# A change to a kernel

A Trainium2 kernel in Tile. Each change is traced through the code before it is run; then its result is given, and at the end why.

## The inputs

From the reference program:

~~~python
D_MODEL = 1024
BATCH = 1
SEQ = 128
DEPTH = 2
DEC_BATCH = 1
DEC_SEQ = 512
PAST_LEN = 128
GRID_W = 64
GROUP_W = D_MODEL // 4
HEAD_DIM = 64
DA_HEADS = GROUP_W // HEAD_DIM
DA_QK = HEAD_DIM // 2
DA_V = HEAD_DIM
MLA_HEADS = GROUP_W // HEAD_DIM
MLA_NOPE = HEAD_DIM
MLA_ROPE = HEAD_DIM // 2
MLA_V = HEAD_DIM
MLA_Q_LORA = GROUP_W
MLA_KV_LORA = GROUP_W // 2
NA_HEADS = GROUP_W // HEAD_DIM
NA_DIM = HEAD_DIM
NA_KR = 8
NA_KC = 16
CONV_CH = GROUP_W
CONV_W = 31
D_FF = 4 * D_MODEL
ROPE_BASE = 10000.0
QBLK = 128
EPS = 1e-6
N_MOD = 6
IN_SIZES = (2 * DA_HEADS * DA_QK, 2 * DA_HEADS * DA_QK, DA_HEADS * DA_V,
            MLA_Q_LORA, MLA_KV_LORA, MLA_ROPE,
            NA_HEADS * NA_DIM, NA_HEADS * NA_DIM, NA_HEADS * NA_DIM,
            2 * CONV_CH)
IN_COLS = sum(IN_SIZES)
IN_OFFSETS = tuple(int(o) for o in np.cumsum(IN_SIZES)[:-1])
MIX_OUT = DA_HEADS * DA_V + MLA_HEADS * MLA_V + NA_HEADS * NA_DIM + CONV_CH
~~~

The reference program's inputs, by name, type and shape:

~~~text
x_prompt: float32 [1, 128, 1024]
x_sample: float32 [1, 512, 1024]
c: float32 [1, 1024]
cache_da_k: float32 [1, 2, 4, 128, 64]
cache_da_v: float32 [1, 2, 4, 128, 64]
cache_mla_ckv: float32 [1, 2, 128, 128]
cache_mla_krope: float32 [1, 2, 128, 32]
cache_na_k: float32 [1, 2, 4, 128, 64]
cache_na_v: float32 [1, 2, 4, 128, 64]
c_ctx: float32 [1024]
w_mod: float32 [2, 1024, 6144]
b_mod: float32 [2, 6144]
g_norm_mix: float32 [2, 1024]
g_norm_ff: float32 [2, 1024]
w_in: float32 [2, 1024, 2464]
da_lambda_q1: float32 [2, 32]
da_lambda_k1: float32 [2, 32]
da_lambda_q2: float32 [2, 32]
da_lambda_k2: float32 [2, 32]
g_da_subln: float32 [2, 64]
g_mla_q: float32 [2, 256]
w_mla_qup: float32 [2, 256, 384]
g_mla_kv: float32 [2, 128]
w_mla_kvup: float32 [2, 128, 512]
na_rpb: float32 [2, 4, 15, 31]
conv_dw: float32 [2, 31, 256]
conv_b: float32 [2, 256]
conv_ln_g: float32 [2, 256]
conv_ln_b: float32 [2, 256]
w_out: float32 [2, 1024, 1024]
w_ff1: float32 [2, 1024, 4096]
w_ff2: float32 [2, 4096, 1024]
g_final: float32 [1024]
~~~

## The kernel

This version passes the check below. Parts that the changes do not touch are left out, as marked.

~~~python
import contextlib
import math
import numpy as np
import concourse.bass as bass
import concourse.tile as tile
from concourse import mybir
F32 = mybir.dt.float32
F32R = mybir.dt.float32r
AF = mybir.ActivationFunctionType
ALU = mybir.AluOpType
AX = mybir.AxisListType
L = 2
T = 640
# ... lines 14 to 23 left out
C_BMOD, C_GMIX, C_GFF, C_DW, C_DB = 0, 48, 56, 64, 126
C_LNG, C_LNB, C_GQ, C_GKV, C_GSUB, NCOL = 128, 130, 132, 134, 135, 136
SH1, SC1, G1, SH2, SC2, G2 = range(6)
# ... lines 27 to 33 left out
F_AT, F_SIZE = _addresses([
    ("x", 20480), ("rope", 4096), ("ident", 512), ("ones", 512), ("bones", 512), ("cols", 2 * NCOL * 4),
    ("gfin", 32), ("mods", 768), ("gs", 128), ("dwh", 248), ("lnh", 16), ("gda", 8),
    ("lam", 64), ("eps", 4), ("sm", 256), ("sq", 80),
    ("c", 8192), ("e", 12800), ("edge", 2048), ("raw", 12288), ("conv", 10960),
    ("mla", 11264), ("tmp", 6144),
# ... lines 40 to 44 left out
A_AT, A_SIZE = _addresses([("va", 6144), ("vb", 6144), ("pt", 5120), ("edge", 2048), ("cr", 512)])
B_AT, B_SIZE = _addresses([("na", 11264), ("da", 11264)])
RATE = (2700,1000,700,900,440)
MODT = 34
# ... lines 49 to 51 left out
PL = (0, 15, 22, 24, 27, 26, 34, 34, 41, 46, 59, 25, 28, 58, 63, 18, 23)
# ... lines 53 to 58 left out
BGP = (100,100,100,100,100)
# ... lines 60 to 65 left out
KINDS = ("D", "D")
# ... lines 67 to 69 left out
class Builder:
    def __init__(self, tc, sb, ps, d):
# ... lines 72 to 79 left out
        self.bg, self.credit = [], 0
# ... lines 81 to 87 left out
        self.mods = self.F("mods", 0, 2, 2, 48)
        self.gs = self.F("gs", 0, 2, 2, 8)
        self.cb = self.F("c", 0, 2, 1024)
        self.norm_at("mla", 6144)
        self.hh = self.R("h", 0, 8, T)
        self.hl = self.R("h", 20480, 8, T)
        self.chains, self.clock = [], 0
        self.banks = [g[:, 0:512] for g in self.gb] + [s[:, a:a + 512] for a in (0, 512) for s in self.sb]
        self.ring = self.banks
        self.junk = None
# ... lines 98 to 111 left out
    def F(self, name, off, *shape):
        return self._view(self.fa, F_AT[name] + off, shape)
    def R(self, name, off, *shape):
        if name in O_AT:
            return self._view(self.ot, O_AT[name] + off, shape)
        return self._view(self.ra, R_AT[name] + off, shape)
    def norm_at(self, name, off):
        self.acc, self.rn = self.F(name, off, T), self.F(name, off + 2560, T)
    def g(self):
        self.gi += 1
        return self.ring[self.gi % len(self.ring)]
# ... lines 123 to 136 left out
    def A(self, name, off, *shape):
        return self._view(self.at, A_AT[name] + off, shape)
# ... lines 139 to 143 left out
    def col(self, l, c, n=1):
        return self.F("cols", (l * NCOL + c) * 4, n)
    def mod(self, l, v, which):
        return self.mods[:, l, v, which * 8:which * 8 + 8]
# ... lines 148 to 150 left out
    def table(self, name):
        load = self.nc.scalar.preload_act_table_set(name)
        for b in self.users:
            self.after(load, b)
        self.users = [load]
# ... lines 156 to 158 left out
    def split(self, hi, lo, src, lo_eng=None):
        nc = self.nc
        nc.scalar.copy(hi, src)
        (lo_eng or nc.gpsimd).tensor_tensor(out=lo, in0=src, in1=hi.bitcast(F32), op=ALU.subtract)
    def w_raw(self, n):
        return self.F("raw", 4096 * (n % 3), 1024) if n != 3 else self.R("oa", 0, 1024)
# ... lines 165 to 169 left out
    def w_hl(self, n):
        i = self.w_slot(n)
        if i < 2:
            return self.R("w", 4096 * i, 1024), self.R("w", 8192 + 4096 * i, 1024)
# ... lines 174 to 179 left out
    def w_cut(self):
        while self.w_split < min(self.w_load, self.ng):
            n = self.w_split
            i = self.w_slot(n)
            if self.held[i] or (i > 1 and self.we is None):
# ... lines 185 to 188 left out
            for j, s in enumerate((slice(0, 512), slice(512, 1024))):
# ... lines 190 to 209 left out
    def fill(self, ns):
        self.credit = min(self.credit + ns, 2500)
        while self.bg and self.credit >= self.bg[0][0]:
            self.credit -= self.bg[0][0]
            self.next_bg()
    @contextlib.contextmanager
    def later(self, by):
        p = self.tc.cur_priority
        self.tc.cur_priority = p + by
        yield
        self.tc.cur_priority = p
    def next_bg(self):
        _, step, by = self.bg.pop(0)
        with self.later(by), (self.tc.issue_after(self.mark.ins) if self.mark and PACE else contextlib.nullcontext()):
            step()
    def chain(self, gen, name=None):
        self.chains.append([gen, 0, name])
    def tick(self, ns=0):
        self.clock += ns
        for ch in list(self.chains):
            if ch[1] <= self.clock:
                wait = next(ch[0], END)
                if wait is END:
# ... lines 233 to 236 left out
    def finish_chains(self, name=None):
        for ch in list(self.chains):
            if name in (None, ch[2]):
                for _ in ch[0]:
                    pass
                self.chains.remove(ch)
    def drain(self, left=0):
        while len(self.bg) > left:
            self.next_bg()
    def mod_load(self, l, j, slot):
        self.nc.sync.dma_start(slot, self.d["wmod"][l, j])
    def mod_dot(self, l, j, slot, v):
        self.nc.vector.tensor_tensor_reduce(
            out=self.junk, in0=slot, in1=self.cb[:, v], scale=1.0, scalar=0.0,
            op0=ALU.mult, op1=ALU.add, accum_out=self.mods[:, l, v, j:j + 1])
    def mod_bias(self, l, which):
        nc = self.nc
        for v in range(2):
            nc.vector.tensor_tensor(out=self.mod(l, v, which), in0=self.mod(l, v, which),
                                    in1=self.col(l, C_BMOD + which * 8, 8), op=ALU.add)
    def mod_gain(self, l, site):
        nc = self.nc
        which, g = (SC1, C_GMIX) if site == 0 else (SC2, C_GFF)
        for v in range(2):
            nc.vector.scalar_tensor_tensor(out=self.gs[:, site, v], in0=self.mod(l, v, which), scalar=1.0,
                                           in1=self.col(l, g, 8), op0=ALU.add, op1=ALU.mult)
    def sumsq(self, m, h, eng):
        nc = self.nc
        t0, t1 = HALF[h]
        sq = self.tmp(t1 - t0) if m else self.acc[:, t0:t1]
        nc.scalar.activation(sq, self.x[:, m, t0:t1], AF.Square)
        self.sum_add()
        if m:
            self.squares = (eng, self.acc[:, t0:t1], sq)
    def sum_add(self):
        if self.squares:
            eng, acc, sq = self.squares
            eng.tensor_tensor(out=acc, in0=acc, in1=sq, op=ALU.add)
# ... lines 275 to 298 left out
    def norm(self, l, site, h):
# ... lines 300 to 302 left out
        yield
        sh = SH1 if site == 0 else SH2
        prev = None
        def low(k, t):
            for v, a, b in self.spans(h):
                nc.vector.scalar_tensor_tensor(out=self.hl[:, k, a:b], in0=t[:, a - t0:b - t0],
                                               scalar=self.mod(l, v, sh)[:, k:k + 1],
                                               in1=self.hh[:, k, a:b].bitcast(F32), op0=ALU.add, op1=ALU.subtract)
        for k in range(8):
# ... lines 312 to 320 left out
            if k < 7:
                yield
        low(*prev)
    def resid(self, l, which, m, h, ps):
        nc = self.nc
        t0, _ = HALF[h]
        for v, a, b in self.spans(h):
            xs = self.x[:, m, a:b]
            self.mark = nc.vector.scalar_tensor_tensor(out=xs, in0=ps[:, a - t0:b - t0], scalar=self.mod(l, v, which)[:, m:m + 1],
                                           in1=xs, op0=ALU.mult, op1=ALU.add)
    def conv_g(self, c):
        return self.F("conv", 2800 * c, 700)
    def conv_y(self, c):
        return self.F("conv", 5600 + 2680 * c, 670)
# ... lines 335 to 339 left out
    def conv_cols(self, l):
        nc = self.nc
        nc.vector.tensor_scalar(out=self.F("dwh", 0, 62), in0=self.col(l, C_DW, 62), scalar1=0.5, scalar2=None, op0=ALU.mult)
        nc.vector.tensor_scalar(out=self.F("lnh", 0, 4), in0=self.col(l, C_LNG, 4), scalar1=0.5, scalar2=None, op0=ALU.mult)
    def conv_taps(self, l, c):
# ... lines 345 to 347 left out
        def first():
            nc.vector.tensor_scalar(out=y, in0=g[:, 0:670], scalar1=dwh[:, c, 0:1],
                                    scalar2=self.col(l, C_DB + c), op0=ALU.mult, op1=ALU.add)
        def tap(j):
            nc.vector.scalar_tensor_tensor(out=y, in0=g[:, j:j + 670], scalar=dwh[:, c, j:j + 1],
                                           in1=y, op0=ALU.mult, op1=ALU.add)
        self.bg.append((450, first, BGP[l]))
        for j in range(1, 31):
            self.bg.append((780, lambda j=j: tap(j), BGP[l]))
        if c == 1:
            self.bg.append((0, lambda: self.chain(self.conv_finish(l, (self.R("oa", 0, 2, T), self.R("oa", 5120, 2, T)))), 0))
    def conv_finish(self, l, dst):
# ... lines 360 to 362 left out
        z = [self.F("conv", 2560 * c, T) for c in range(2)]
        lnh = self.F("lnh", 0, 2, 2)
        ys = self.F("conv", 0, 670)
        nc.gpsimd.tensor_tensor(out=ys, in0=y[0], in1=y[1], op=ALU.add)
        for _ in range(CY):
            yield
        ps = [self.g(), self.g()]
        for b, (u0, u1, _) in enumerate(seq):
            nc.tensor.matmul(ps[b][:, 0:u1 - u0], self.ones, ys[:, u0:u1], start=True, stop=True)
        for c in range(2):
            for b, (u0, u1, _) in enumerate(seq):
                nc.vector.scalar_tensor_tensor(out=y[c][:, u0:u1], in0=ps[b][:, 0:u1 - u0], scalar=-1.0 / 256,
                                               in1=y[c][:, u0:u1], op0=ALU.mult, op1=ALU.add)
        yield
# ... lines 377 to 379 left out
        nc.gpsimd.tensor_tensor(out=z[0], in0=z[0], in1=z[1], op=ALU.add)
        for _ in range(CZ):
            yield
        r = [self.F("e", 6144, 512), self.A("cr", 0, 128)]
        ps = [self.g(), self.g()]
        for b, (u0, u1, t0) in enumerate(seq):
            nc.tensor.matmul(ps[b][:, 0:u1 - u0], self.ones, z[0][:, t0:t0 + u1 - u0], start=True, stop=True)
        for b, (u0, u1, t0) in enumerate(seq):
            self.rsq(r[b], ps[b][:, 0:u1 - u0], 1.0 / 256)
        yield
        for c in range(2):
            for b, (u0, u1, t0) in enumerate(seq):
                nc.vector.tensor_tensor(out=z[c][:, t0:t0 + u1 - u0], in0=y[c][:, u0:u1], in1=r[b], op=ALU.mult)
            nc.vector.tensor_scalar(out=z[c], in0=z[c], scalar1=lnh[:, 0, c:c + 1], scalar2=lnh[:, 1, c:c + 1],
                                    op0=ALU.mult, op1=ALU.add)
            yield
# ... lines 396 to 400 left out
        yield
        for c in range(2):
            nc.vector.scalar_tensor_tensor(out=z[c], in0=th[c], scalar=1.0, in1=z[c], op0=ALU.add, op1=ALU.mult)
        yield
        for c in range(2):
# ... lines 406 to 409 left out
            yield
    def rope(self, dst, src, t0, n, rows=slice(0, 128)):
        nc = self.nc
        sh = self.tmp(n)[rows]
        nc.vector.stream_shuffle(sh, src, SHUF)
        nc.vector.tensor_tensor(out=dst, in0=src, in1=self.cosT[rows, t0:t0 + n], op=ALU.mult)
        nc.gpsimd.tensor_tensor(out=sh, in0=sh, in1=self.sinT[rows, t0:t0 + n], op=ALU.mult)
        nc.gpsimd.tensor_tensor(out=dst, in0=dst, in1=sh, op=ALU.add)
# ... lines 418 to 420 left out
    def pieces(self, evac):
        wv = self.w_get(128)
        for h, (t0, t1) in enumerate(HALF):
# ... lines 424 to 428 left out
            yield
    def conv_evac(self, l, c, part):
        nc = self.nc
        def evac(h, ps):
            t0, t1 = HALF[h]
            if part == "b":
                self.tabled(nc.scalar.activation(self.F("conv", 5600 + 2680 * c, T)[:, t0:t1], ps[:, 0:t1 - t0], AF.Tanh, scale=0.5))
                return
            th = self.F("conv", 5600 + 2680 * c, T)
# ... lines 438 to 440 left out
            nc.vector.scalar_tensor_tensor(out=out, in0=th[:, t0:t0 + nl].rearrange("p (w r) -> p w r", r=8), scalar=1.0,
                                           in1=ps[:, 0:nl].rearrange("p (w r) -> p w r", r=8), op0=ALU.add, op1=ALU.mult)
            if t1 > NLAT:
                nc.vector.scalar_tensor_tensor(out=g[:, 557:685], in0=th[:, 512:640], scalar=1.0,
                                               in1=ps[:, nl:t1 - t0], op0=ALU.add, op1=ALU.mult)
                self.conv_taps(l, c)
        return evac
    def in_conv(self, l, chain):
# ... lines 449 to 453 left out
        for k in range(8):
            next(chain, None)
# ... lines 456 to 464 left out
    def v(self, name):
        return self.A("va" if name == "na" else "vb", 0, 6, 256)
    def in_v(self, l, name):
# ... lines 468 to 473 left out
        kr = self.F("mla", 0, 256)
        if da:
            nc.gpsimd.memset(kr, 0.0)
        for k0, k1 in ((0, 3), (3, 6), (6, 8)) if da else ((0, 4), (4, 8)):
            wv = self.w_get(n)
            for j in range(5):
# ... lines 480 to 483 left out
                if k1 == 8:
                    if da:
                        nc.scalar.copy(kr[:, 64 + 32 * j:96 + 32 * j], acc[j][:, 256:288])
                    nc.scalar.copy(v[:, 5 if j == 4 else j], acc[j][:, 0:256])
# ... lines 488 to 492 left out
    def in_kr(self, l, src):
# ... lines 494 to 499 left out
        nc.scalar.copy(kr[64:96, 640:768], ps[64:96, NLAT:T])
        nc.sync.dma_start(self.d["mkr"][l], kr[64:96, 640:768])
        for t in (0, 256):
            self.rope(kr[64:96, t:t + 256], ps[64:96, t:t + 256], t, 256, rows=slice(64, 96))
# ... lines 504 to 507 left out
    def na_evac(self, l, p, kind):
        nc = self.nc
        def evac(h, ps):
# ... lines 511 to 516 left out
            nc.scalar.copy(k[:, t0:t0 + nl], ps[:, 0:nl])
            if t1 > NLAT:
                nc.scalar.copy(k[:, 640:768], ps[:, nl:t1 - t0])
                nc.sync.dma_start(self.d["nak"][l, :, p], k[:, 640:768])
        return evac
    def da_evac(self, l, p, kind):
        nc = self.nc
        def evac(h, ps):
# ... lines 525 to 527 left out
            if t1 > NLAT:
                c0 = 512 if kind == "q" else 640
                nc.scalar.copy(dst[:, c0:c0 + 128], ps[:, nl:t1 - t0])
# ... lines 531 to 534 left out
    def mla_raw(self):
        return self.F("mla", 0, 2, T), self.F("mla", 5120, KEYS), self.F("mla", 8192, KEYS)
    def lora_norm(self, srcs, gains, scale):
# ... lines 538 to 540 left out
        for s in srcs:
            sq = self.tmp(n)
            nc.scalar.activation(sq, s, AF.Square)
            sqs.append(sq)
        if len(sqs) > 1:
            nc.gpsimd.tensor_tensor(out=sqs[0], in0=sqs[0], in1=sqs[1], op=ALU.add)
        for _ in range(3):
            yield
# ... lines 549 to 554 left out
    def in_mla(self, l):
# ... lines 556 to 558 left out
        def ev_q(i):
            def evac(h, ps):
                t0, t1 = HALF[h]
                nc.scalar.copy(qd[:, i, t0:t1], ps[:, 0:t1 - t0])
            return evac
        def ev_kv(h, ps):
            t0, t1 = HALF[h]
            nl = min(t1, NLAT) - t0
            nc.scalar.copy(ckv[:, t0:t0 + nl], ps[:, 0:nl])
            if t1 > NLAT:
                nc.scalar.copy(ckv[:, 640:768], ps[:, nl:t1 - t0])
        def lora():
            for t0, t1 in HALF:
                yield from self.lora_norm([qd[:, 0, t0:t1], qd[:, 1, t0:t1]],
                                          [self.col(l, C_GQ), self.col(l, C_GQ + 1)], 1.0 / 256)
                yield
            for t0, t1 in ((0, 256), (256, 512), (640, 768)):
                yield from self.lora_norm([ckv[:, t0:t1]], [self.col(l, C_GKV)], 1.0 / 128)
                yield
            nc.sync.dma_start(self.d["mckv"][l], ckv[:, 640:768])
            self.split(*self.mla_cn(), ckv)
        yield from self.pieces(ev_q(0))
        yield from self.pieces(ev_q(1))
        yield from self.pieces(ev_kv)
        self.da_cut(0)
        self.chain(self.da_stacks(0))
        self.chain(lora())
# ... lines 586 to 588 left out
    def turn_out(self, u):
        self.pti += 1
        n = u["nb"] * 128
        u["pt"] = self.A("pt", 2560 * (self.pti % 2), n)
        self.nc.scalar.copy(u["pt"], u["t"][:, 0:n])
    def pv(self, u, p, vals):
        u["o"] = self.g()[:, 0:128]
        for b, v in enumerate(vals):
            self.nc.tensor.matmul(u["o"], v[:, p * 128:p * 128 + 128] if v.shape[1] > 128 else v, u["pt"][:, b * 128:b * 128 + 128],
                                  start=b == 0, stop=b == len(vals) - 1)
    def o_copy(self, u, h, i, row):
        r = slice(64 * (h % 2), 64 * (h % 2) + 64)
        self.nc.scalar.copy(row[r, i * 128:i * 128 + 128], u["o"][r])
    def o_split(self, u, h, i):
        r, c = slice(64 * (h % 2), 64 * (h % 2) + 64), slice(i * 128, i * 128 + 128)
        hi, lo = (self.R("ob", off, 2, T)[r, h // 2, c] for off in (0, 5120))
# ... lines 605 to 613 left out
    def edge(self, p):
        return self.F("edge", 0, 4, 128) if p else self.A("edge", 0, 4, 128)
# ... lines 616 to 627 left out
    def na_unit(self, l, h, i, orow):
        nc = self.nc
        p, r0 = h // 2, 64 * (h % 2)
        rows = slice(r0, r0 + 64)
        q = self.qk_q("na", p)[rows, i * 128:i * 128 + 128]
        k = self.qk_k("na", p)[rows]
# ... lines 634 to 649 left out
        def mx():
# ... lines 651 to 653 left out
            else:
                kind = (0, 1, 1, 2)[i]
                nc.vector.tensor_tensor_reduce(out=u["s_"], in0=u["s_"], in1=self.na_bias(kind), scale=-1.0,
                                               scalar=3e38, op0=ALU.add, op1=ALU.min, accum_out=m)
# ... lines 658 to 697 left out
    def stk(self, mm):
        return self.R("h", 5632 * mm, T), self.R("h", 5632 * mm + 2560, KEYS)
    def da_hl(self):
        return [self.R("h", 22528 + o, n) for o, n in ((0, T), (2560, T), (5120, KEYS), (8192, KEYS))]
# ... lines 702 to 708 left out
    def da_stacks(self, p):
        for par in range(2):
            yield from self.da_stack(p, par)
    def da_stack(self, p, par):
        nc = self.nc
        qh, ql, kh, kl = (a.bitcast(F32) for a in self.da_hl())
        for mm in (2 * par, 2 * par + 1):
            rows = slice(32 * mm, 32 * mm + 32)
            sq, sk = (a.bitcast(F32) for a in self.stk(mm))
            for b in range(4):
                to = slice(32 * b, 32 * b + 32)
                nc.sync.dma_start(sq[to], (qh, qh, ql, ql)[b][rows])
                nc.sync.dma_start(sk[to], (kh, kl, kh, kl)[b][rows])
                if b % 2:
                    yield
    def da_unit(self, l, h, i, orow):
# ... lines 725 to 728 left out
        sq = self.F("sq", 40 * (h // 2 % 2), 5, 2)
# ... lines 730 to 747 left out
        def sc():
# ... lines 749 to 755 left out
            nc.vector.scalar_tensor_tensor(out=e1, in0=e2, scalar=r, in1=e1, op0=ALU.mult, op1=ALU.add)
            nc.gpsimd.tensor_scalar(out=sq[:, i, h % 2:h % 2 + 1], in0=s[:, 0:1], scalar1=s[:, 0:1], scalar2=64.0 * EPS,
# ... lines 758 to 765 left out
    def pipeline(self, l, hooks):
# ... lines 767 to 770 left out
        rows = [self.F("conv", 5120 + 2560 * p, T) for p in range(2)]
# ... lines 772 to 774 left out
        for t in range(n + depth):
            if t < n:
                make, h, i = order[t]
                units.append(make(l, h, i, rows[h // 2]))
            for p in PROGRAM:
                if p == "|":
                    yield t
# ... lines 782 to 788 left out
                if stage == "oc" and make == self.da_unit and h % 2 == 1 and i == 4:
                    self.chain(self.da_finish(l, h // 2, rows[h // 2]), "da")
            if t in hooks:
                hooks[t]()
    def da_finish(self, l, p, row):
        nc = self.nc
        o = (self.R("oa", 0, 2, T), self.R("oa", 5120, 2, T))
        sq = self.F("conv", 0, T)
        nc.scalar.activation(sq, row, AF.Square)
        eb = self.F("conv", 2560, T)
        src = self.F("sq", 40 * p, 10)
        nc.gpsimd.tensor_copy(eb.rearrange("p (a b) -> p a b", b=64), src.unsqueeze(2).to_broadcast([128, 10, 64]))
        for _ in range(5):
            yield
        for t0, t1 in ((0, 512), (512, 640)):
            ps = self.g()
            nc.tensor.matmul(ps[:, 0:t1 - t0], self.bones, sq[:, t0:t1], start=True, stop=False)
            for t in range(t0, t1, 128):
                nc.tensor.matmul(ps[:, t - t0:t - t0 + 128], eb[:, t:t + 128], self.ident, start=False, stop=t + 128 == t1)
            r = sq[:, t0:t1]
            self.tabled(nc.scalar.activation(r, ps[:, 0:t1 - t0], AF.Ln, scale=1.0 / 64))
            nc.scalar.activation(r, r, AF.Exp, scale=-0.5)
        yield
        nc.vector.scalar_tensor_tensor(out=row, in0=row, scalar=self.F("gda", 4 * l, 1), in1=sq,
                                       op0=ALU.mult, op1=ALU.mult)
        yield
        self.split(o[0][:, p], o[1][:, p], row)
    def out_pieces(self, l, regs, ngran, mt, last=False):
        kt = 2 * len(regs)
        mv = [(self.R(r, 0, 2, T), self.R(r, 5120, 2, T)) for r in regs]
# ... lines 819 to 827 left out
        def after(m, h, ps):
            self.resid(l, G1, m, h, ps)
            if last:
                self.sumsq(m, h, self.nc.gpsimd if h or m < PM else self.nc.vector)
        if last:
            ws = [self.w_get(width) for _ in range(ngran)]
            for h in range(2):
                for gi, wv in enumerate(ws):
                    for mm in range(mt):
# ... lines 837 to 842 left out
                        yield
# ... lines 844 to 846 left out
        for gi in range(ngran):
            wv = self.w_get(width)
            for mm in range(mt):
                for h in range(2):
# ... lines 851 to 855 left out
                    yield
    def mla_cn(self):
        return self.R("h", 33792, KEYS), self.R("h", 36864, KEYS)
    def kv_up(self, l):
# ... lines 860 to 866 left out
        for p in range(2):
            for c0 in (0, 384):
                ps = self.g()
                wc = slice(p * 128, p * 128 + 128)
                self.mm3(ps[:, 0:384], (w[0][:, wc], w[1][:, wc]), (cn[0][:, c0:c0 + 384], cn[1][:, c0:c0 + 384]), True, True)
                nc.scalar.copy(self.mk[0:64, 2 * p, c0:c0 + 384], ps[0:64, 0:384])
                nc.vector.tensor_copy(self.mk[0:64, 2 * p + 1, c0:c0 + 384], ps[64:128, 0:384])
                yield
        v = self.v("na")
        for j in range(6):
# ... lines 877 to 881 left out
            nc.scalar.copy(v[:, j], ps)
            yield
    def q_up(self, l):
        nc = self.nc
        qd = self.mla_raw()[0]
        qn = (self.R("ob", 0, 2, T), self.R("ob", 5120, 2, T))
# ... lines 888 to 890 left out
        for _ in range(4):
            yield
        wv = self.w_get(384)
        rot = self.tmp(T)
        for m in (2, 0, 1):
            for h, (t0, t1) in enumerate(HALF):
# ... lines 897 to 906 left out
                yield
# ... lines 908 to 911 left out
    def ff_lead(self, l):
        self.norm_at("conv", 0)
        for self.out_n in range(1, 9):
            next(self.out)
            yield
    def hid(self, c, m):
        if c % 2:
            return self.R("oa", 2560 * m, T), self.R("ob", 2560 * m, T)
# ... lines 920 to 943 left out
    def outer(self, ws, ps, h, k):
        t0, t1 = HALF[h]
        for i, wv in enumerate(ws):
# ... lines 947 to 957 left out
    def ff1_start(self, l):
# ... lines 959 to 962 left out
        for pair in range(2):
            ws += [self.w_get(128) for _ in range(2)]
            ps = self.banks[6:]
            if pair == 0:
                self.ring = self.banks[:6]
# ... lines 968 to 980 left out
        self.ring = self.banks
# ... lines 982 to 988 left out
            self.mm3(ps[:, 0:t1 - t0], (wv[0][:, k, cols], wv[1][:, k, cols]), (hi[:, t0:t1], lo[:, t0:t1]), k == 0, k == 3)
        return ps
    def ff2(self, l, c, q):
        wv = self.w_get(256)
        for h in range(2):
            for mm in range(2):
                m = 2 * q + mm
                ps = self.ff2_piece(l, c, wv, m, mm, h)
                if h == 1 and mm == 1:
                    self.w_done()
                self.resid(l, G2, m, h, ps)
            self.tick(1200)
    def ff2_end(self, l, c, chain):
        ws = [self.w_get(256) for _ in range(4)]
        for h in range(2):
            for q in range(4):
                for mm in range(2):
                    m = 2 * q + mm
                    ps = self.ff2_piece(l, c, ws[q], m, mm, h)
                    if h == 1 and mm == 1:
                        self.w_done()
                    self.resid(l, G2, m, h, ps)
                    self.sumsq(m, h, self.nc.vector)
                    if h == 1:
                        for _ in range((LEADM, LEADF)[l].count(m)):
                            next(chain)
        if l + 1 < L:
            self.sum_add()
    def lam(self, l):
        nc = self.nc
        lv = self.A("cr", 0, 2, 2, 32)
        nc.sync.dma_start(self.A("cr", 0, 128), self.d["lamv"][l].partition_broadcast(128))
        pr = self.tmp(64).rearrange("p (a b) -> p a b", b=32)
        nc.gpsimd.tensor_tensor(out=pr, in0=lv[:, :, 0], in1=lv[:, :, 1], op=ALU.mult)
        sm = self.small(2)
        nc.vector.tensor_reduce(out=sm, in_=pr, axis=AX.X, op=ALU.add)
        nc.scalar.activation(sm, sm, AF.Exp)
        init = 0.8 - 0.6 * math.exp(-0.3 * l)
        lam = self.F("lam", 4 * l, 1)
        nc.vector.tensor_tensor(out=lam, in0=sm[:, 1:2], in1=sm[:, 0:1], op=ALU.subtract)
        nc.vector.tensor_scalar(out=lam, in0=lam, scalar1=-init, scalar2=None, op0=ALU.add)
        nc.vector.tensor_scalar(out=self.F("gda", 4 * l, 1), in0=self.col(l, C_GSUB), scalar1=1.0 - init, scalar2=None,
                                op0=ALU.mult)
    def start(self):
        nc, d = self.nc, self.d
        self.table(TABLE_TANH)
        ct = self.F("sq", 0, 8, 2)
        nc.sync.dma_start(ct, d["ct"])
        nc.scalar.dma_start(self.F("ident", 0, 256), d["cst"][:, 1024:1280])
        for l in range(L):
            nc.gpsimd.dma_start(self.F("cols", l * NCOL * 4, NCOL), d["cols"][l])
# ... lines 1040 to 1046 stand in the diff
        for k in range(8):
            if k == XPOS:
                for i in range(2):
                    self.mod_load(0, js[i], ring[i])
            nc.sync.dma_start(self.x[:, k], d["xT"][:, k])
        if XPOS == 8:
            for i in range(2):
                self.mod_load(0, js[i], ring[i])
        for _ in range(4):
            self.w_dma()
        nc.vector.memset(self.eps, EPS)
        nc.vector.tensor_reduce(out=sel, in_=self.ident.rearrange("p (g r) -> p r g", r=32)[:, 0:2], axis=AX.X, op=ALU.add)
        gain = self.gs[:, 1, 0]
        nc.vector.scalar_tensor_tensor(out=gain, in0=self.col(0, C_BMOD + SC1 * 8, 8), scalar=1.0, in1=self.col(0, C_GMIX, 8),
                                       op0=ALU.add, op1=ALU.mult)
        th = self.small(4 * 4).rearrange("p (a b) -> p a b", b=2)
        self.tabled(nc.scalar.activation(th, ct, AF.Tanh, scale=0.5))
        self.table(TABLE_LN)
        nc.vector.tensor_scalar(out=th, in0=th, scalar1=0.5, scalar2=0.5, op0=ALU.mult, op1=ALU.add)
        nc.vector.tensor_tensor(out=ct, in0=ct, in1=th, op=ALU.mult)
        for v in range(2):
            for k in range(8):
                nc.tensor.transpose(self.sb[1 + v][:, k * 128:k * 128 + 128], ct[:, k, v:v + 1].to_broadcast([128, 128]), self.ident)
        seq = ((0, 0, NLAT), (1, NLAT, T))
        ps = [self.gb[1][:, 0:NLAT], self.sb[0][:, 0:T - NLAT]]
        first = 0 if SUMS[0] == "D" else 1
        bufs = [self.F(*p, T) for p in (("tmp", 0), ("tmp", 3072), ("mla", 6144), ("conv", 8192))]
        for k in range(8):
            sq = bufs[k % 4]
            nc.scalar.activation(sq, self.x[:, k], AF.Square)
            if k % 2 and SUMS[k // 2] == "V":
                nc.vector.tensor_tensor(out=sq, in0=bufs[k % 4 - 1], in1=sq, op=ALU.add)
            if k % 2 or SUMS[k // 2] == "D":
                for v, a, b in seq:
                    nc.tensor.matmul(ps[v], self.ones, sq[:, a:b], start=k == first, stop=k == 7)
        for v in range(2):
            for j, a in enumerate((0, 512)):
                if CB[2 * v + j] == "A":
                    nc.scalar.copy(self.cb[:, v, a:a + 512], self.sb[1 + v][:, a:a + 512])
                else:
                    nc.vector.tensor_copy(self.cb[:, v, a:a + 512], self.sb[1 + v][:, a:a + 512])
        for v, a, b in seq:
            self.rsq(self.rn[:, a:b], ps[v], 1.0 / 1024)
        pm = self.gb[0][:, 0:32].rearrange("p (a b) -> p a b", b=2)
        acc = [self.sb[0][:, 0:512], self.sb[0][:, 512:1024], self.sb[1][:, 0:512], self.sb[1][:, 512:1024]]
        acb = [self.gb[1], self.sb[2][:, 0:512], self.sb[2][:, 512:1024], self.gb[0]]
        ws = [self.w_get(128) for _ in range(4)]
        def conv(i, h, k):
            ps = (acb if h else acc)[i]
            t0, t1 = HALF[h]
            self.mm3(ps[:, 0:t1 - t0], (ws[i][0][:, k], ws[i][1][:, k]), (self.hh[:, k, t0:t1], self.hl[:, k, t0:t1]),
                     k == 0, k == 7)
        def dots(k):
            part = self.sb[2][:, 512 * (k % 2):512 * (k % 2) + 256]
            for i in (2 * k, 2 * k + 1):
                w = ring[i % n].rearrange("p (a b) -> p a b", b=128)
                c0 = 128 * (i % 2)
                for kt in range(8):
                    g = 32 * (kt % 4)
                    nc.tensor.matmul(part[g:g + 2, c0:c0 + 128], ct[:, kt], w[:, kt], start=kt < 4, stop=kt > 3)
                if 2 <= i < 16 - n:
                    self.mod_load(0, js[i + n], ring[i % n])
            nc.scalar.copy(rows[k % 2], part)
        def gather(k):
            for i in (2 * k, 2 * k + 1):
                c0 = 128 * (i % 2)
                nc.tensor.matmul(pm[:, i], rows[k % 2][:, c0:c0 + 128], sel, start=True, stop=True)
        def norm(k):
            i, j = 2 * k, 2 * k + 1
            m = self.mods[:, 0, :, js[j]]
            nc.vector.tensor_scalar(out=m, in0=pm[:, j], scalar1=self.col(0, C_BMOD + js[j]), scalar2=None, op0=ALU.add)
            nc.vector.tensor_scalar(out=self.gs[:, 0, :, k], in0=pm[:, i], scalar1=self.col(0, C_GMIX + k),
                                    scalar2=gain[:, k:k + 1], op0=ALU.mult, op1=ALU.add)
            t = bufs[k % 4]
            for v, a, b in seq:
                sh = self.mod(0, v, SH1)[:, k:k + 1]
                nc.vector.scalar_tensor_tensor(out=t[:, a:b], in0=self.x[:, k, a:b], scalar=self.gs[:, 0, v, k:k + 1],
                                               in1=self.rn[:, a:b], op0=ALU.mult, op1=ALU.mult)
                nc.scalar.activation(self.hh[:, k, a:b], t[:, a:b], AF.Identity, bias=sh)
            return t
        def low(k, t):
            for v, a, b in seq:
                nc.vector.scalar_tensor_tensor(out=self.hl[:, k, a:b], in0=t[:, a:b],
                                               scalar=self.mod(0, v, SH1)[:, k:k + 1],
                                               in1=self.hh[:, k, a:b].bitcast(F32), op0=ALU.add, op1=ALU.subtract)
        dots(0)
        self.w_cut()
        for i in range(2, n + 2):
            self.mod_load(0, js[i], ring[i % n])
        gather(0)
        dots(1)
        for k in range(8):
            t = norm(k)
            if k < 7:
                gather(k + 1)
            if k < 6:
                dots(k + 2)
            low(k, t)
            for i in range(4):
                conv(i, 0, k)
# ... lines 1147 to 1152 stand in the diff
        self.conv_zero()
        self.conv_cols(0)
        self.table(TABLE_TANH)
        evs = [self.conv_evac(0, i // 2, "ba"[i % 2]) for i in range(4)]
        for i in range(4):
            evs[i](0, acc[i])
        for i in range(4):
            for k in range(8):
                conv(i, 1, k)
# ... lines 1162 to 1167 stand in the diff
        n = len(ring)
        state = {"loaded": 0}
        def load():
            i = state["loaded"]
            if i < len(js):
                self.mod_load(l, js[i], ring[i % n])
                state["loaded"] += 1
        def job(i, v):
            if i == 0 and v == 0:
                for _ in range(n):
                    load()
            w = ring[i % n]
            if kinds[i % len(kinds)] == "D":
                self.mod_dot(l, js[i], w, v)
            else:
                p = w if v else prod
                nc.gpsimd.tensor_tensor(out=p, in0=w, in1=self.cb[:, v], op=ALU.mult)
                nc.scalar.activation(p, p, AF.Copy, accum_out=self.mods[:, l, v, js[i]:js[i] + 1])
            if v == 0:
                return
            load()
            if js[i] % 8 == 7:
                self.mod_bias(l, js[i] // 8)
                if js[i] // 8 == SC2:
                    self.mod_gain(l, 1)
        return [(1150 if kinds[i % len(kinds)] == "D" else 0, lambda i=i, v=v: job(i, v), by) for i in range(len(js)) for v in range(2)]
    def mix(self, l):
        nc, d = self.nc, self.d
        if l == 0:
            self.start()
        else:
            self.conv_zero()
# ... lines 1200 to 1209 stand in the diff
        self.in_v(l, "na")
        for p in range(2):
# ... lines 1212 to 1219 stand in the diff
        self.ring = self.gb
        def rest():
            for p in range(2):
                nc.sync.dma_start(self.qk_k("da", p)[:, 512:640], d["cdak"][l, :, p])
                yield from self.pieces(self.da_evac(l, p, "q"))
                yield from self.pieces(self.da_evac(l, p, "k"))
            yield from self.in_mla(l)
        plan = [(PL[0], PL[1], rest(), 14), (PL[15], PL[16], self.out_pieces(l, ["oa"], 2, 4), 16), (PL[3], PL[4], self.kv_up(l), 10), (PL[5], PL[6], self.out_pieces(l, ["ob"], 2, 4), 16),
                (PL[7], PL[8], self.q_up(l), 10), (PL[9], PL[10], self.out_pieces(l, ["oa"], 2, 4), 16),
                (PL[13], PL[14], self.ff_lead(l), 8)]
        hooks = {PL[2]: lambda: self.da_cut(1), PL[11]: lambda: self.chain(self.da_stack(1, 0)),
# ... lines 1231 to 1241 stand in the diff
            for job in [j for j in plan if t >= j[2]]:
                done, pos, t0, t1, gen, n = job
                if pos == 0 and t0 == PL[9]:
                    self.finish_chains("da")
                pos += 1
                while done < n and done * (t1 - t0) * 3 < pos * n:
                    next(gen)
                    done += 1
                job[:2] = done, pos
                if done == n:
                    for _ in gen:
                        pass
                    plan.remove(job)
            self.tick(RATE[3 if t < MODT else 4])
        self.drain()
        self.finish_chains()
    def ff(self, l):
        nc = self.nc
        self.ring = self.banks
        self.junk = self.F("e", 0, 1024)
        ring = [self.F("e", 4096, 1024), self.F("e", 8192, 1024), self.F("mla", 0, 1024)]
        self.bg = []
        if l + 1 < L:
            self.bg = self.mod_jobs(l, [G2], ring, BGP[4]) + self.mod_jobs(l + 1, range(6), ring, BGP[4])
        self.ff1_start(l)
        self.drain(min(len(self.bg), 96))
        for c in range(1, 8):
            for q in range(4):
                self.ff1(c, q)
                self.ff2(l, c - 1, q)
        self.drain()
        self.table(TABLE_LN)
        self.norm_at("mla", 6144)
        if l + 1 < L:
            self.mod_gain(l + 1, 0)
            self.lead = self.norm(l + 1, 0, 0)
        else:
            self.lead = self.final(0)
        self.ff2_end(l, 7, self.lead)
        if l + 1 == L:
            self.last_square = True
            second = self.final(1)
            next(second)
            for _ in self.lead:
                pass
            for _ in second:
                pass
    def final(self, h):
        nc = self.nc
        gf = self.F("gfin", 0, 8)
        t0, t1 = HALF[h]
        r = self.rms_r(h)
        yield
        done = 0
        for k in range(8):
# ... lines 1297 to 1301 left out
            yield
# ... lines 1303 to 1334 left out
_INS = {
    "xT": (128, 8, T), "ct": (128, 8, 2), "wg": (L, NGRAN, 128, 1024), "wmod": (L, 48, 128, 1024), "cols": (L, 128, NCOL),
# ... lines 1337 to 1354 left out
def _bias_layout(rpb):
# ... lines 1356 to 1364 left out
    for kind, tile_i in enumerate((0, 1, 3)):
# ... lines 1366 to 1371 left out
def _layout(a):
    perm = np.arange(512).reshape(8, 64).T.reshape(-1)
    x = np.concatenate([a["x_sample"][0][perm], a["x_prompt"][0]], axis=0)
    colsP = lambda v: v.reshape(-1, 128).T
    wg = np.zeros((L, NGRAN, 128, 1024), np.float32)
    cols = np.empty((L, 128, NCOL), np.float32)
    for l in range(L):
# ... lines 1379 to 1381 left out
        def gran(w):
            k, n = w.shape
            g.append(w.reshape(k // 128, 128, n).transpose(1, 0, 2).reshape(128, -1))
        def mt(base, i):
            gran(win[:, base + i * 128:base + i * 128 + 128])
        for c in range(2):
            mt(off[9] + 256, c)
            mt(off[9], c)
        def vv(base):
            gran(win[0:512, base:base + 256])
            gran(win[512:1024, base:base + 256])
        vv(off[8])
        for p in range(2):
            mt(off[6], p)
            mt(off[7], p)
        wkr = np.concatenate([win[:, off[2]:off[2] + 256], win[:, off[5]:off[5] + 32]], axis=1)
        for k in (0, 384, 768):
            gran(wkr[k:k + 384])
        for p in range(2):
            mt(off[0], p)
            mt(off[1], p)
        mt(off[3], 0)
        mt(off[3], 1)
        mt(off[4], 0)
        wo = a["w_out"][l]
        for q in range(2):
            gran(wo[768:1024, q * 512:q * 512 + 512])
        gran(a["w_mla_kvup"][l].reshape(128, 4, 2, 64).transpose(0, 2, 1, 3).reshape(128, 512))
        for q in range(2):
            gran(wo[512:768, q * 512:q * 512 + 512])
        qup = a["w_mla_qup"][l].reshape(256, 4, 96)
        gran(np.concatenate([qup[:, :, 0:64].reshape(256, 256), qup[:, :, 64:96].reshape(256, 128)], axis=1))
        for base in (0, 256):
            for q in range(2):
                gran(wo[base:base + 256, q * 512:q * 512 + 512])
        f1, f2 = a["w_ff1"][l], a["w_ff2"][l]
        for c in range(9):
            for q in range(4):
                if c < 8:
                    m = c * 4 + q
                    gran(f1[:, m * 128:m * 128 + 128])
                if c > 0:
                    gran(f2[(c - 1) * 512:c * 512, q * 256:q * 256 + 256])
        assert len(g) == NGRAN
        for i, t in enumerate(g):
            wg[l, i, :, :t.shape[1]] = t
        dw = a["conv_dw"][l]
        cols[l] = np.concatenate([
            colsP(a["b_mod"][l]), colsP(a["g_norm_mix"][l]), colsP(a["g_norm_ff"][l]), dw[:, 0:128].T, dw[:, 128:256].T,
            colsP(a["conv_b"][l]), colsP(a["conv_ln_g"][l]), colsP(a["conv_ln_b"][l]), colsP(a["g_mla_q"][l]),
            colsP(a["g_mla_kv"][l]), np.tile(a["g_da_subln"][l], 2)[:, None]], axis=1)
    wmod = a["w_mod"].reshape(L, 1024, 48, 128).transpose(0, 2, 3, 1)
# ... lines 1434 to 1439 stand in the diff
        "xT": x.reshape(T, 8, 128).transpose(2, 1, 0), "wg": wg,
        "ct": np.stack([a["c"][0], a["c_ctx"]]).reshape(2, 8, 128).transpose(2, 1, 0), "wmod": wmod, "cols": cols,
        "lamv": np.concatenate([a["da_lambda_q1"], a["da_lambda_k1"], a["da_lambda_q2"], a["da_lambda_k2"]], axis=1),
        "gfin": colsP(a["g_final"]), "cst": _constants(), "nab": _bias_layout(a["na_rpb"]),
        "cdak": pairs(a["cache_da_k"]), "cdav": vals(a["cache_da_v"]), "cckv": a["cache_mla_ckv"][0].transpose(0, 2, 1),
        "ckr": a["cache_mla_krope"][0].transpose(0, 2, 1), "cnak": pairs(a["cache_na_k"]), "cnav": vals(a["cache_na_v"]),
    }
def kernel(**inputs):
    import concourse.bacc as bacc
    from concourse.bass_utils import run_bass_kernel_spmd
    a = {k: np.asarray(v) for k, v in inputs.items()}
    arrays = {f"in_{k}": np.ascontiguousarray(v) for k, v in _layout(a).items()}
    nc = bacc.Bacc("TRN2", target_bir_lowering=False, num_devices=1)
    d = {}
    for k, s in _INS.items():
        assert arrays[f"in_{k}"].shape == s, (k, arrays[f"in_{k}"].shape, s)
        d[k] = nc.dram_tensor(f"in_{k}", s, F32, kind="ExternalInput").ap()
    for k, s in _OUTS.items():
        d[k] = nc.dram_tensor(f"out_{k}", s, F32, kind="ExternalOutput").ap()
    with tile.TileContext(nc, **TCK) as tc:
        with tc.tile_pool(name="sb", bufs=1) as sb, \
                tc.tile_pool(name="ps", bufs=1, space=bass.MemoryType.PSUM) as ps:
            Builder(tc, sb, ps, d).run()
    r = run_bass_kernel_spmd(nc, [arrays], core_ids=[0]).results[0]
    o = {k: r[f"out_{k}"] for k in _OUTS}
    y = o["y"].transpose(2, 1, 0).reshape(T, 1024)
    inv = np.arange(512).reshape(64, 8).T.reshape(-1)
    keys = lambda k: np.ascontiguousarray(
        k.reshape(L, 2, 64, 2, 128).transpose(0, 3, 1, 4, 2).reshape(1, L, 4, 128, 64))
    vals = lambda v: np.ascontiguousarray(v.reshape(L, 128, 4, 64).transpose(0, 2, 1, 3)[None])
    return (np.ascontiguousarray(y[512:][None]), np.ascontiguousarray(y[:512][inv][None]), keys(o["dak"]), vals(o["dav"]),
            np.ascontiguousarray(o["mckv"].transpose(0, 2, 1)[None]), np.ascontiguousarray(o["mkr"].transpose(0, 2, 1)[None]),
            keys(o["nak"]), vals(o["nav"]))
~~~

## The check

Each version is built for the chip and then run in the instruction-level simulator with its race detector on. The run must end, and the outputs must be finite and agree with the reference within bounds. A version can fail by a data race, a semaphore race, a deadlock, NaN or inf, wrong values, a read of memory that it has not written, or a refusal by the build. The simulator fills memory that was never written with NaN and refuses most reads of bytes that still belong to an earlier tile. Tile gives a tile its slot at its first write; tiles of one tag take their slots in the order in which the code first writes them, while other ready work may be reordered; a deadlock over slots is found when the kernel is built. The race detector takes semaphore waits and drains, with what follows from them, as order. Queue order serves between TensorE's matmuls and transposes, except in the row-tile case below; on another engine it does not order a compute instruction's write after an earlier compute instruction's read, whatever the distance. It also counts as data races, when nothing orders them, two engines on one PSUM bank and 32-partition quadrant, reads included; two matmuls from different row tiles of one tiling mode into one bank and quadrant; and two Pool instructions in which different Q7 cores both read or both write the same 16 partitions, the cores being counted from each operand's start partition. A wait on an engine's compute instruction covers its earlier compute instructions. Most reads of SBUF or PSUM bytes last written under another tensor's name are refused, padding included.

## Change 1, to the kernel above

~~~diff
--- before.py
+++ after.py
@@ -1040,7 +1040,8 @@
         ring = [self._view(self.at, 4096 * s, (1024,)) for s in range(4)] + [self.F("e", 4096 * s, 1024) for s in range(3)]
         ring += [self.R(r, a, 1024) for r, a in (("oa", 4096), ("ob", 0), ("ob", 4096))]
         rows = [self.F("conv", 1024 * s, 256) for s in range(2)]
-        sel = self.F("conv", 2048, 2)
+        self.ct, self.sel = ct, self.F("sq", 64, 2)
+        sel = self.sel
         js = [w * 8 + k for k in range(8) for w in (SC1, SH1)]
         n = len(ring)
         self.ng = 4
@@ -1147,6 +1148,7 @@
         self.ng = L * NGRAN
         for _ in range(3):
             self.w_dma()
+        self.chain(self.mod_rows(0, (G1, SC2, SH2)))
         nc.sync.dma_start(self.F("rope", 0, 1152), d["cst"][:, 0:1152])
         nc.sync.dma_start(self.F("bones", 0, 128), d["cst"][:, 1280:1408])
         nc.sync.dma_start(self.F("gfin", 0, 8), d["gfin"])
@@ -1162,6 +1164,46 @@
             self.w_done()
             evs[i](1, acb[i])
         self.table(TABLE_LN)
+    def mod_rows(self, l, whichs):
+        nc = self.nc
+        ring = [self.A("vb", 4096 * s, 2, 512) for s in range(3)] + [self.F("e", 0, 2, 512)]
+        ring += [self.F("mla", 4096 * s, 2, 512) for s in range(2)]
+        rows = [self.F("e", 4096 + 2048 * s, 512) for s in range(2)]
+        js = [w * 8 + 4 * i for w in whichs for i in range(2)]
+        tiles = [(j, i) for j in js for i in range(4)]
+        n = len(ring)
+        def load(t):
+            if t < len(tiles):
+                j, i = tiles[t]
+                nc.sync.dma_start(ring[t % n], self.d["wmod"][l, j + i].rearrange("p (a b) -> p a b", b=512))
+        for t in range(n):
+            load(t)
+        ctp = self.F("mla", 8192, 8, 32)
+        nc.vector.memset(ctp, 0.0)
+        nc.vector.tensor_copy(ctp[:, :, 0:2], self.ct)
+        yield
+        for g, j in enumerate(js):
+            part = None
+            for half in range(2):
+                if part is None:
+                    part = self.g()
+                for i in (2 * half, 2 * half + 1):
+                    t = 4 * g + i
+                    for a in range(2):
+                        c0 = 64 * (i % 2) + 32 * a
+                        nc.tensor.matmul(part[c0:c0 + 32], ctp[:, 2 * i + a], ring[t % n][:, a], start=half == 0, stop=half == 1)
+                for i in (2 * half, 2 * half + 1):
+                    load(4 * g + i + n)
+                if half == 0:
+                    yield
+            nc.scalar.copy(rows[g % 2], part)
+            yield
+            for a in range(4):
+                nc.tensor.matmul(part[:, 2 * a:2 * a + 2], rows[g % 2][:, 128 * a:128 * a + 128], self.sel, start=True, stop=True)
+            nc.vector.tensor_tensor(out=self.mods[:, l, :, j:j + 4], in0=part[:, 0:8].rearrange("p (a v) -> p v a", v=2),
+                                    in1=self.col(l, C_BMOD + j, 4).unsqueeze(1).to_broadcast([128, 2, 4]), op=ALU.add)
+            if j // 8 == SC2 and j % 8 == 4:
+                self.mod_gain(l, 1)
     def mod_jobs(self, l, whichs, ring, by, kinds="D", prod=None):
         nc = self.nc
         js = [w * 8 + i for w in whichs for i in range(8)]
@@ -1200,10 +1242,6 @@
             self.conv_cols(l)
             self.in_conv(l, self.lead)
         self.swap(l, "bt")
-        if l == 0:
-            self.junk = self.F("e", 0, 1024)
-            self.bg = self.mod_jobs(0, [G1], [self.A("vb", 4096 * s, 1024) for s in range(3)], BGP[2], KINDS[0],
-                                    self.F("e", 4096, 1024)) + self.bg
         self.lam(l)
         for kind in range(3):
             self.na_bias_load(l, 0, kind)
@@ -1212,8 +1250,7 @@
             nc.sync.dma_start(self.qk_k("na", p)[:, 512:640], d["cnak"][l, :, p])
             self.mtile(self.na_evac(l, p, "q"))
             self.mtile(self.na_evac(l, p, "k"))
-        if l == 0:
-            self.drain(min(len(self.bg), 62))
+        self.finish_chains()
         self.edge_load(0)
         self.edge_load(1)
         self.in_v(l, "da")
@@ -1231,11 +1268,6 @@
                  PL[12]: lambda: self.chain(self.da_stack(1, 1))}
         hooks[DR] = self.drain
         hooks[60] = lambda: self.swap(l, "we")
-        if l == 0:
-            def mods():
-                self.junk = self.R("h", 33792, 1024)
-                self.bg = self.mod_jobs(0, [SC2, SH2], [self.F("mla", 4096 * s, 1024) for s in range(2)], BGP[3])
-            hooks[MODT] = mods
         self.out, self.out_n, self.norm_a = self.out_pieces(l, ["ob"], 2, 4, last=True), 0, self.norm(l, 1, 0)
         plan = [[0, 0, *p] for p in plan]
         for t in self.pipeline(l, hooks):
@@ -1434,6 +1466,8 @@
     wmod = np.ascontiguousarray(wmod)
     for j in (*range(SC1 * 8, SC1 * 8 + 8), *range(SH1 * 8, SH1 * 8 + 8)):
         wmod[0, j] = a["w_mod"][0, :, j * 128:j * 128 + 128].reshape(8, 128, 128).transpose(1, 0, 2).reshape(128, 1024)
+    for j in (*range(G1 * 8, G1 * 8 + 8, 4), *range(SC2 * 8, SC2 * 8 + 8, 4), *range(SH2 * 8, SH2 * 8 + 8, 4)):
+        wmod[0, j:j + 4] = a["w_mod"][0, :, j * 128:j * 128 + 512].reshape(4, 2, 128, 512).transpose(0, 2, 1, 3).reshape(4, 128, 1024)
     pairs = lambda k: k[0].reshape(L, 2, 2, 128, 64).transpose(0, 2, 4, 1, 3).reshape(L, 128, 2, 128)
     vals = lambda v: v[0].transpose(0, 2, 1, 3).reshape(L, 128, 256)
     return {
~~~

### Trace

1. The hunks in order.
   - Hunk 1: `sel` moves from `conv` byte 2048 to `sq` byte 64, and `ct` and `sel` become attributes.
   - Hunk 2: `self.chain(self.mod_rows(0, (G1, SC2, SH2)))` is queued in `start`.
   - Hunk 3: `mod_rows` is new. It uses a six-slot ring in `vb`, `e` and `mla`, two `rows` in `e`, `ctp` in `mla`, and one bank `part` per group.
   - Hunk 4: the G1 `mod_jobs` before `lam` go.
   - Hunk 5: `self.finish_chains()` replaces the l == 0 drain, for both layers.
   - Hunk 6: the `MODT` hook with SC2 and SH2 goes.
   - Hunk 7: `wmod[0]` gets a new layout for G1, SC2 and SH2.

2. `sel` and `ct`. `ct` is `F("sq", 0, 8, 2)`, 64 bytes; `sel` is bytes 64 to 72 of the 80 in `sq`. They are disjoint and in bounds. Is `sel` written before use? `nc.vector.tensor_reduce(out=sel, ...)` in `start` stands ahead of its first reader. Are both alive later? `da_unit` takes `sq` at 40*(0 or 1), 40 bytes each, so it overwrites both. It runs only from `pipeline`, after `finish_chains()`. The last `ct` write, `ct*th`, also comes in `start`.

3. Weight layout. For `j` in G1, SC2, SH2 and `j%8` in 0, 4, 512 columns go through `.reshape(4, 2, 128, 512).transpose(0, 2, 1, 3)`. Tile i, partition p, half a then holds row (2i+a)*128+p. The kernel loads `wmod[l, j + i]` as (a b) with b=512 and pairs `ring[t % n][:, a]` with `ctp[:, 2 * i + a]`. `ct` is [p, k, v] with k the same block index, so they match. G2, left to `ff`, keeps the old layout, and so does layer 1. SC1 and SH1 are untouched.

4. Accumulation, group g=0. Half 0, i=0: c0=0, 32; i=1: c0=64, 96, all `start=True`. Half 1, i=2 and 3: the same four c0 with start False, stop True. Does one start clear another's partial sum? The Trainium skill's PSUM page gives the zero region as the bank times the written quadrants. Each output is exactly one quadrant, so the four groups are independent. All use 128 contraction rows, so only column tiles differ; the cross-row-tile rule is not met. Output is 512 fp32, one bank.

5. Undefined data in `part`? `ctp` is 32 columns wide, zeroed by memset with columns 0:2 copied from `ct`, so all 32 rows of every quadrant are written, 30 as zeros. The copy into `rows[g % 2]` reads 128 x 512 defined values.

6. Gather. `sel[p, r]` sums `ident` over four blocks, so it is 1 where p%32 == r, r<2. `rows[:, 128a:128a+128]` as stationary and `sel` as moving give [128, 2], the sum over the four quadrants. Four such results land in columns 2a..2a+2 with `start=True`. Starts clear bits, not data, and nothing accumulates afterwards. The target is the bank just copied out, whose read-before-write Tile tracks. `"p (a v) -> p v a"` is [128, 2, 4], and so are `mods[:, l, :, j:j+4]` and the broadcast bias. VectorE has one PSUM input. For j=40 and the like, C_BMOD+j is the right column. The gain is formed when j//8==SC2 and j%8==4, after both halves of SC2.

7. Ring trips, n=6, 24 tiles. First: loads 0..5. At g=0, half 0, loads 6 and 7 go to slots 0 and 1, just read by i=0, 1. Middle, g=3, half 1: t=14, 15 use slots 2, 3, then loads 20, 21 go to the same slots. Last, g=5: t=20..23, and loads beyond 23 are skipped. Each load is traced after the matmuls reading its slot; Tile orders write after read.

8. Bytes. `at`: va 0, vb 6144, pt 12288, edge 17408, cr 19456. Ring slots cover 6144 to 18432: vb, pt and 1024 bytes of edge. `lam` uses cr only, NA values use va. `edge_load(0)`, `in_v(l, "da")` and the pipeline's pt all follow `finish_chains()`. The removed G1 ring had the same three slots. In `e`, 0 to 8192 is used; the removed code named 0 to 4096 as junk and 4096 to 8192 as product buffer. Where `na_bias` lies is not printed. It was loaded while that junk was live, which rules out 0 to 4096; 4096 to 8192 remains unseen.

9. `mla`: ring 0 to 8192, `ctp` 8192 to 9216. `norm_at("mla", 6144)` puts `rn` at 8704 to 11264. Does `ctp` overwrite a live `rn`? The generator body runs only at a tick or at `finish_chains`. The `rn` reads stand in `norm(k)` before the chain is even queued. `kr` in `mla` is memset only for da, after the finish. Ordered.

10. Banks. `start` uses all eight banks by name, so a chain step inside its second convolution half would clobber them. The printed lines there call `conv`, `w_done`, `evs` and no tick.

11. `part` is held over two yields while others call `g()`. Could eight other allocations intervene? After `start` the ring is `self.banks`, eight long. The users before `finish_chains` are `in_v` with five accumulators and `mtile` with one per half. The tick places are left out. If `in_v` ticks once per j over two chunks, the chain takes one bank per two ticks: its fourth allocation would come round to `acc[0]` about tick 7 or 8, after chunk 2, j=0 has copied it out; the fifth reaches `acc[1]` about tick 9, also copied. In the other direction, five accumulators plus a few mtile banks within two ticks stay under eight. No printed line shows a wrap.

12. Removed drains. With G1 gone from the front, `bg` holds only the 62 conv taps, which may start earlier. If they end early, `conv_finish` joins the chains and `finish_chains` may run it; its `e` 6144 scratch is ordered against `rows[1]` by Tile. In layer 1 the call only completes chains sooner. The removed `MODT` hook queued the SC2 and SH2 jobs within the pipeline; these values now exist before the pipeline. `junk` is set again in `ff` before its jobs.

13. Engine legality: HWDGE plain loads, a VectorE memset and copy in SBUF, ScalarE reading PSUM; no Pool access to PSUM. No semaphore is written by hand.

14. Weighing: the riskiest new access is `part` kept across yields on a shared ring, closed as far as shown by the eight-long `self.banks` and the counts in step 11. Second is `e` 4096 to 8192 beside the unseen bias. Either would spoil the result. The algebra, layout and liveness agree, so the forecast is a pass.

Verdict before the run: it passes the check (chance of passing: 77 in 100).

### Result

The version passed the check. It also gave the right result on a Trainium2 chip.

## Why change 1 passed

A near version read memory that it had not written, or went out of bounds:

~~~text
RuntimeError: Attempt to read data for psum tensor g0_63 (id: 1) accessed memory that's partially uninitialized
~~~

From that version to this one:

~~~diff
--- before.py
+++ after.py
@@ -1179,4 +1179,7 @@
         for t in range(n):
             load(t)
+        ctp = self.F("mla", 8192, 8, 32)
+        nc.vector.memset(ctp, 0.0)
+        nc.vector.tensor_copy(ctp[:, :, 0:2], self.ct)
         yield
         for g, j in enumerate(js):
@@ -1189,5 +1192,5 @@
                     for a in range(2):
                         c0 = 64 * (i % 2) + 32 * a
-                        nc.tensor.matmul(part[c0:c0 + 2], self.ct[:, 2 * i + a], ring[t % n][:, a], start=half == 0, stop=half == 1)
+                        nc.tensor.matmul(part[c0:c0 + 32], ctp[:, 2 * i + a], ring[t % n][:, a], start=half == 0, stop=half == 1)
                 for i in (2 * half, 2 * half + 1):
                     load(4 * g + i + n)
~~~

The place most easily broken is `nc.scalar.copy(rows[g % 2], part)`, which reads all 128 partitions and 512 columns of a bank from `self.g()`. The line that keeps it right is `nc.tensor.matmul(part[c0:c0 + 32], ctp[:, 2 * i + a], ...)`. Its four `c0` values, 0, 32, 64 and 96, with 32 rows each, cover the bank. `ctp` is zeroed by `memset` first, so 30 rows of each quadrant are written as zeros.

The near version wrote `part[c0:c0 + 2]`: 8 rows out of 128. Its message names psum tensor `g0_63`, "partially uninitialized"; the reader is likely that copy. The rule, from the check and the message, is that every element such a copy reads must have been written, and last under the same tensor's name.

`dots` in the passing kernel also writes `part[g:g + 2]` and copies all of `part`. There the bank is a half of `self.sb[2]`, which the transposes into `self.sb[1 + v]` had filled on all 128 partitions.

The four column groups in one bank are sound by the PSUM page: a start clears bits over the bank times the quadrants written, here exactly one. `sel` then picks rows with p%32 below 2, so the zero rows add nothing.

The trace in hindsight. The forecast was right. Step 5 decided it: 32 defined rows per quadrant before the full copy; step 4 closed the zero region.

Step 6 is false in "For j=40 and the like": `js` is 16, 20, 32, 36, 24, 28, so 40 never occurs. Step 12 is false in "holds only the 62 conv taps": each `conv_taps` adds 31 entries and c == 1 adds the `conv_finish` launcher, so 63.

Step 11 rested on unprinted tick places, step 8 on the unprinted place of the bias, and step 10 on the printed lines of `start`, which is printed whole. The pass settles that none of these spoiled the result in the built schedule.

To carry over. When a matmul writes a few rows per quadrant and a copy then reads the whole bank, check who wrote the remaining rows of that particular bank; an identical pattern elsewhere may lean on an earlier full write.
